# A change to a kernel

A Trainium2 kernel in Tile for eight cores. Each change is traced through the code before it is run; then its result is given, and at the end why.

## The inputs

From the reference program:

~~~python
D_MODEL = 1024
BATCH = 1
SEQ = 2048
DEPTH = 1
HEAD_DIM = 64
GLA_WIDTH = 3 * D_MODEL // 8
HGRN_WIDTH = 3 * D_MODEL // 8
MLSTM_WIDTH = D_MODEL - GLA_WIDTH - HGRN_WIDTH
GLA_HEADS = GLA_WIDTH // HEAD_DIM
GLA_DK = HEAD_DIM // 2
GLA_GATE_RANK = 16
GLA_GATE_TAU = 16.0
HGRN_HEADS = HGRN_WIDTH // HEAD_DIM
HGRN_DK = HEAD_DIM
MLSTM_HEADS = MLSTM_WIDTH // HEAD_DIM
MLSTM_CONV = 4
D_FF = 4 * D_MODEL
CHUNK = 64
EPS = 1e-6
IN_SPLITS = (GLA_HEADS * GLA_DK, GLA_HEADS * GLA_DK, GLA_WIDTH, GLA_GATE_RANK, GLA_WIDTH,
             HGRN_HEADS * HGRN_DK, HGRN_HEADS * HGRN_DK, HGRN_WIDTH, HGRN_WIDTH,
             2 * MLSTM_WIDTH, MLSTM_WIDTH, MLSTM_HEADS, MLSTM_HEADS, MLSTM_WIDTH)
D_IN = sum(IN_SPLITS)
IN_OFFSETS = tuple(int(o) for o in np.cumsum(IN_SPLITS)[:-1])
kernel_name = 'hybrid_gla_hgrn2_mlstm_adaln_trunk'
_first_inputs = setup_float32
_narrow_inputs = setup_float32
~~~

The reference program's inputs, by name, type and shape, before any split over the cores:

~~~text
x: bfloat16 [1, 2048, 1024]
c: bfloat16 [1, 1024]
w_ada: bfloat16 [1, 1024, 6144]
b_ada: bfloat16 [1, 6144]
norm_mix: bfloat16 [1, 1024]
norm_mlp: bfloat16 [1, 1024]
w_in: bfloat16 [1, 1024, 3736]
gla_w_gate: bfloat16 [1, 16, 192]
gla_b_gate: bfloat16 [1, 192]
gla_norm: bfloat16 [1, 64]
hgrn_lb_logits: bfloat16 [1, 384]
hgrn_norm: bfloat16 [1, 64]
mlstm_conv: bfloat16 [1, 4, 512]
mlstm_gate_b: bfloat16 [1, 8]
mlstm_norm: bfloat16 [1, 256]
w_out: bfloat16 [1, 1024, 1024]
w_ff1: bfloat16 [1, 1024, 4096]
w_ff2: bfloat16 [1, 4096, 1024]
final_norm: bfloat16 [1024]
~~~

## The kernel

This version passes the check below. Parts that the changes do not touch are left out, as marked.

~~~python
import ml_dtypes
import numpy as np
from concourse import bass, mybir
A = mybir.AluOpType
AF = mybir.ActivationFunctionType
AX = mybir.AxisListType
BF = mybir.dt.bfloat16
F32 = mybir.dt.float32
U16 = mybir.dt.uint16
NCORE = 8
T = 256
EPS = 1e-6
PAYW = 514
PIECES = ((0, 2), (64, 2), (128, 4), (160, 4), (192, 4), (224, 4))
BFN = ml_dtypes.bfloat16
def input_shard_spec():
    ax = ("core_a", "core_b", "hbm")
    return {"w_ada": (None, ax, None), "c": (None, ax)}
def _tables():
    p = np.arange(128)
    ident = np.eye(128, dtype=np.float32)
    ii = np.arange(32)[None, :]
    jj = (p % 32)[:, None]
    lv = [jj == ii]
    for l in range(5):
        B = 1 << l
# ... lines 27 to 50 left out
def kernel(tc, ins, outs):
    nc = tc.nc
    V, S, G, PE = nc.vector, nc.scalar, nc.gpsimd, nc.tensor
# ... lines 54 to 62 left out
    def link(a, b, cls):
        tc.add_manual_dep(a.ins, b.ins.name, mybir.DependencyInfo(cls, mybir.DependencyReason.DATA), reason="order")
    def dep(a, b):
        link(a, b, mybir.DependencyClass.Sync)
    def order(a, b):
        link(a, b, mybir.DependencyClass.NoSync)
    phase = [None, []]
    def act(*a, **k):
        i = S.activation(*a, **k)
        if phase[0] is not None:
            order(i, phase[0])
        phase[1].append(i)
        return i
    def table(name):
        t = S.preload_act_table_set(name)
        for i in phase[1]:
            order(t, i)
        phase[0], phase[1] = t, []
    loads = []
    def wload(dst, src, after=None):
        i = nc.sync.dma_start(out=dst, in_=src)
        if len(loads) >= 3:
            dep(i, loads[-3])
        if after is not None:
            dep(i, after)
        loads.append(i)
        return i
    with tc.sbuf_pool(name="wts", bufs=10) as wp, tc.sbuf_pool(name="per", bufs=1) as per, \
            tc.psum_pool(name="psz", bufs=4) as pz, tc.psum_pool(name="pss", bufs=1) as pss:
        def zt(shape=(128, 512), dt=F32):
            return pz.tile(list(shape), dt, name="z", tag="z")
        def st(g, shape=(128, 2, 512), dt=F32):
            return pss.tile(list(shape), dt, name=f"sc{g}", tag=f"sc{g}")
        def wtile(cols):
            return wp.tile([128, 8, cols], BF, name="w", tag="w")
        mg1 = per.tile([128, 8, 16], F32, name="mg1")
        mg2 = per.tile([128, 8, 32], F32, name="mg2")
        gsc = per.tile([128, 8, 16], F32, name="gsc")
        gath32 = per.tile([128, 8, PAYW // 2], F32, name="gath")
# ... lines 102 to 104 left out
        def gather(dst, src, s):
            inc = mcc.remote_dma_broadcast_einops(dst, src, remote_sem=msem[s], repeat="R p f -> S p R f")
            mcc.wait_inc(msem[s], inc, acquire=[dst])
        cb = per.tile([128, 1], BF, name="cb")
        idb = per.tile([128, 128], BF, name="idb")
        R0 = per.tile([64, 128], BF, name="R0")
        R1 = per.tile([16, 128], BF, name="R1")
        big = per.tile([128, 324], BF, name="big")
        small = per.tile([4, 388], F32, name="small")
        negb = per.tile([68, 512], BF, name="negb")
        cm = per.tile([128, 24], F32, name="cm")
        wgp = per.tile([17, 6, 64], BF, name="wgp")
        gb0 = per.tile([4, 2], BF, name="gb0")
        wg = per.tile([128, 8, 96], BF, name="wg")
        xtm = per.tile([128, 2, 1024], BF, name="xtm")
# ... lines 120 to 130 left out
        xh = ep.tile([3, 1024], BF, name="xh")
# ... lines 132 to 140 left out
        onesb = per.tile([128, 128], BF, name="onesb")
        onesf = per.tile([128, 256], F32, name="onesf")
        epst = per.tile([128, 1], F32, name="epst")
# ... lines 144 to 146 left out
        gl = per.tile([17, T], BF, name="gl")
        GT = per.tile([96, T], F32, name="GT")
        Lh = per.tile([68, T], BF, name="Lh")
        acc = [per.tile([128, 2, 6, 32], BF, name=f"acc{g}") for g in range(2)]
# ... lines 151 to 155 left out
        ST = [per.tile([128, 2, 6, 128], BF, name=f"ST{g}") for g in range(2)]
        for g in range(2):
            G.memset(ST[g][:], 0.0)
        Q0 = per.tile([128, 3, T], BF, name="q0", tag="q0")
        K0 = per.tile([128, 3, T], BF, name="k0", tag="k0")
        sgc = per.tile([128, 1], F32, name="sgc")
        cond = per.tile([128, 1], BF, name="cond")
# ... lines 163 to 170 left out
        def modpart(w, n, nm, s):
            p = zt()
            for u in range(n):
                mm_i = PE.matmul(p[:, u:u + 1], w[:, u * 128:(u + 1) * 128], cond[:], start=True, stop=True, skip_group_check=True)
            ml = per.tile([128, n], F32, name=nm + "l")
            mg = (mg1, mg2)[s]
            fin = V.tensor_copy(ml[:], p[:, 0:n])
            if steps:
                order(fin, list(steps.values())[-1])
            gather(mg[:], ml[:], s)
            return mg, fin, mm_i
        mg1, mod1, mod1m = modpart(ada1f, 16, "m1", 0)
        def wcols(a, b, after=None):
            t = wtile(b - a)
            wload(t[:, 0:4, :], w_in[:, 0:4, a:b], after)
            wload(t[:, 4:8, :], w_in[:, 4:8, a:b], after)
            return t
# ... lines 188 to 203 left out
        ada2 = wp.tile([128, 8, 512], BF, name="w", tag="w")
# ... lines 205 to 215 left out
        col0 = per.tile([128, 64], F32, name="col0")
# ... lines 217 to 219 left out
        col1 = per.tile([128, 16], F32, name="col1")
# ... lines 221 to 226 left out
        W = 260
        hT = per.tile([128, 8, W], BF, name="hT", tag="hT")
        V.memset(hT[:, :, 0:1], 0.0)
        ssh = ep.tile([3, 1], F32, name="ssh")
        jk = ep.tile([128, 1024], BF, name="jk")
        jk2 = ep.tile([128, 1024], BF, name="jk2")
        jkh = ep.tile([3, 1024], BF, name="jkh")
        xs = ep.tile([128, 2, 1024], BF, name="xs")
        xhs = ep.tile([3, 1024], BF, name="xhs")
        xsum = [ep.tile([128, 2], F32, name=f"xsum{a}") for a in range(2)]
# ... lines 237 to 241 left out
        slot = [(0, 0), (0, 1), (0, 2), (0, 3), (1, 0), (2, 0), (2, 1), (2, 2)]
# ... lines 243 to 248 left out
        mod1s = per.tile([128, 16], F32, name="mod1s")
# ... lines 250 to 252 left out
        gs1 = per.tile([128, 8], F32, name="gs1")
# ... lines 254 to 260 left out
        idf = per.tile([128, 128], F32, name="idf")
        V.tensor_copy(idf[:], idb[:])
        lvm = per.tile([128, 6, 32], U16, name="lvm")
        lv_i = V.tensor_copy(lvm[:], big[:, 0:192].rearrange("p (a b) -> p a b", b=32))
        caus = big[:, 192:320]
        oneh = per.tile([128, 4], F32, name="oneh")
# ... lines 267 to 276 left out
        hh0 = ep.tile([128, 8, 3], F32, name="hh0")
# ... lines 278 to 282 left out
        Q = [Q0, mp.tile([128, 3, T], BF, name="q1", tag="q1")]
        K = [K0, mp.tile([128, 3, T], BF, name="k1", tag="k1")]
        F = [mp.tile([128, 3, T], F32, name=f"f{g}", tag=f"f{g}") for g in range(2)]
        Fb = [mp.tile([128, 3, T], BF, name=f"fb{g}", tag=f"fb{g}") for g in range(2)]
        S01 = [None, None]
        pay32 = mp.tile([128, PAYW // 2], F32, name="pay")
        scal = mp.tile([128, 16], F32, name="scal")
        gb = mp.tile([4, 2], F32, name="gb")
        V.tensor_copy(gb[:], gb0[:])
        V.memset(scal[:], 0.0)
        def perm(x):
            return x.rearrange("p (w c) -> p c w", c=8)
        def nat(x):
            return x.rearrange("p (c w) -> p c w", c=8)
        def zchan(ps, w, c0, m, n0=4, n=T, after=None):
            for k in range(8):
                i = PE.matmul(ps, w[:, k, c0:c0 + m], hT[:, k, n0:n0 + n], start=(k == 0), stop=(k == 7))
                if k == 0 and after is not None:
                    order(i, after)
            return i
# ... lines 303 to 305 left out
        mi4 = mp.tile([4, T], F32, name="mi4", tag="mi4")
        mf4 = mp.tile([4, T], F32, name="mf4", tag="mf4")
        l4 = mp.tile([4, T], F32, name="l4", tag="l4")
        m4 = mp.tile([4, T], F32, name="m4", tag="m4")
        b4 = mp.tile([4, T], F32, name="b4", tag="b4")
        V.tensor_scalar(mf4[:], pg[64:68, 0:T], gb[:, 1:2], None, A.add)
        V.tensor_scalar(mi4[:], pg[32:36, 0:T], gb[:, 0:1], None, A.add)
        ga = mp.tile([128, 3, T], F32, name="ga", tag="ga")
# ... lines 314 to 351 left out
        def st2():
            turn[0] ^= 1
            return st(turn[0])
        def blk(x, g, t, r, c):
            return perm(x[g][r, t, :])[:, c, :]
        def tchain(g):
            t32, tb = F[g], Fb[g]
            Tl[g], Tb[g] = [], []
            for l in range(8):
# ... lines 361 to 363 left out
                tn = mp.tile([128, 3, n], F32, name=f"T{g}{l}")
# ... lines 365 to 371 left out
                if l < 4:
                    tb = mp.tile([128, 3, n], BF, name=f"Tb{g}{l}")
                    S.activation(tb[:], tn[:], AF.Copy)
            Tl[g].append(t32)
        def unit32(g, lvl):
            u = st2()
            for t in range(3):
                for a in range(2):
                    for c in range(4):
                        for par in range(2):
                            r = slice(par * 64, par * 64 + 64)
                            x = (t * 2 + a) * 32
                            PE.matmul(u[c * 32:c * 32 + 32, par, x:x + 32], blk(K, g, t, r, a * 4 + c), blk(Q, g, t, r, a * 4 + c),
                                      start=True, stop=True, skip_group_check=True, tile_position=(par * 64, c * 32))
            return lambda: V.copy_predicated(acc[g][:], lvm[:, lvl:lvl + 1, :].unsqueeze(1).to_broadcast([128, 2, 6, 32]),
                                             u[:, :, 0:192].rearrange("p b (x i) -> p b x i", i=32))
        def advance(g, l):
            q, k, t32 = Q[g], K[g], Tl[g][l]
            B = 1 << l
            if l < 5:
# ... lines 392 to 398 left out
                else:
                    qn = mp.tile([128, 3, T], BF, name=f"qn{g}")
                    kn = mp.tile([128, 3, T], BF, name=f"kn{g}")
# ... lines 402 to 418 left out
        def tree(g, room):
# ... lines 420 to 424 left out
            for l in range(8):
                if l < 5:
                    fin = unit32(g, l + 1)
                elif l == 5:
                    u = st2()
                    for t in range(3):
                        for a in range(2):
                            for c in range(2):
                                for par in range(2):
                                    r = slice(par * 64, par * 64 + 64)
                                    x = (t * 2 + a) * 32
                                    PE.matmul(u[c * 64:c * 64 + 32, par, x:x + 32], K[g][r, t, a * 128 + c * 64:a * 128 + c * 64 + 32], Q[g][r, t, a * 128 + c * 64 + 32:a * 128 + c * 64 + 64],
                                              start=True, stop=True, skip_group_check=True, tile_position=(par * 64, c * 64))
                    def fin(u=u):
                        for c in range(2):
                            S.activation(ST[g][c * 64:c * 64 + 32, :, :, c * 64 + 32:c * 64 + 64],
                                         u[c * 64:c * 64 + 32, :, 0:192].rearrange("p b (x i) -> p b x i", i=32), AF.Copy)
                        for c in range(4):
                            r = slice(c * 32, c * 32 + 32)
                            G.tensor_copy(ST[g][r, :, :, c * 32:c * 32 + 32], acc[g][r])
                elif l == 6:
                    u = st2()
                    for t in range(3):
                        for a in range(2):
                            for par in range(2):
                                r = slice(par * 64, par * 64 + 64)
                                x = (t * 2 + a) * 64
                                PE.matmul(u[0:64, par, x:x + 64], K[g][r, t, a * 128:a * 128 + 64], Q[g][r, t, a * 128 + 64:a * 128 + 128],
                                          start=True, stop=True, skip_group_check=True, tile_position=(par * 64, 0))
                    def fin(u=u):
                        S.activation(ST[g][0:64, :, :, 64:128], u[0:64, :, 0:384].rearrange("p b (x i) -> p b x i", i=64), AF.Copy)
                else:
                    u = st2()
                    for t in range(3):
                        for par in range(2):
                            r = slice(par * 64, par * 64 + 64)
                            PE.matmul(u[:, par, t * 128:t * 128 + 128], K[g][r, t, 0:128], Q[g][r, t, 128:256],
                                      start=True, stop=True, skip_group_check=True, tile_position=(par * 64, 0))
                    def fin(u=u):
                        S01[g] = mp.tile([128, 2, 3, 128], BF, name=f"S01{g}", tag=f"fb{g}")
                        S.activation(S01[g][:], u[:, :, 0:384].rearrange("p b (t i) -> p b t i", i=128), AF.Copy)
# ... lines 466 to 479 left out
        sg = mp.tile([128, 3, T], BF, name="sg", tag="sg")
        zq = mp.tile([128, 4, W], BF, name="zq", tag="zq")
        vt = mp.tile([128, 2, 768], BF, name="vt")
        vm = mp.tile([128, 2, 4, 65], BF, name="vm")
        gate = mp.tile([128, 2, 1024], BF, name="gate")
        V.memset(vm[:, :, :, 64:65], 1.0)
        qkm = mp.tile([128, 4, T], BF, name="qkm")
        sgm = mp.tile([128, 4, T], BF, name="sgm", tag="sgm")
        cdg = per.tile([128, 16, 128], BF, name="cdg", tag="cdg")
        for j in range(16):
            G.tensor_scalar(cdg[:, j, :], idb[:], col1[:, c_conv + j:c_conv + j + 1], None, A.mult)
        sel = small[:, 0:256].rearrange("k (i p) -> k i p", i=2)
        one4 = small[:, 256:384]
# ... lines 493 to 496 left out
        lend = mp.tile([128, 4], F32, name="lend")
        colT = mp.tile([128, 2, 96], F32, name="colT")
        wk = mp.tile([128, 2, 4], F32, name="wk")
        mod2s = per.tile([128, 32], F32, name="mod2s")
        gs2 = per.tile([128, 8], F32, name="gs2")
        g1, sh2, sc2, g2 = [mod2s[:, i * 8:(i + 1) * 8] for i in range(4)]
        box = {}
        def zchang(ps, w, c0, m, n0=4, n=T):
            for k in range(8):
                PE.matmul(ps, w[:, k, c0:c0 + m], hT[:, k, n0:n0 + n], start=(k == 0), stop=(k == 7))
                yield 1
        def ztokg(us, a, parts):
            for k in range(8):
                for u, (w, c0, n) in zip(us, parts):
                    PE.matmul(u[:, 0:n], hT[:, k, 4 + a * 128:132 + a * 128], w[:, k, c0:c0 + n], start=(k == 0), stop=(k == 7))
                    yield n / 256
        def ztok(a, parts):
            us = [zt() for _ in parts]
            for _ in ztokg(us, a, parts):
                pass
            return us
        def kt_t(g):
            kt = per.tile([128, 2, 384], BF, name="kt0", tag="q0")
            tp = zt((128, 1024), BF)
            for a in range(2):
                for t in range(3):
                    PE.transpose(tp[:, (a * 3 + t) * 128:(a * 3 + t + 1) * 128], K[g][:, t, a * 128:(a + 1) * 128], idb[:])
            S.activation(kt[:].rearrange("p a f -> p (a f)"), tp[:, 0:768], AF.Copy)
            return kt
        kt1 = []
        def kt_half(a):
            if not kt1:
                kt1.append(mp.tile([128, 2, 384], BF, name="kt1", tag="q1"))
            tp = zt((128, 1024), BF)
            for t in range(3):
                PE.transpose(tp[:, t * 128:(t + 1) * 128], K[1][:, t, a * 128:(a + 1) * 128], idb[:])
            S.activation(kt1[0][:, a, :], tp[:, 0:384], AF.Copy)
        def endstate(g, kt):
            up = zt()
            for t in range(3):
                for a in (1, 0):
                    PE.matmul(up[:, t * 128:t * 128 + 128], kt[:, a, t * 128:(t + 1) * 128],
                              vt[:, a, g * 384 + t * 128:g * 384 + (t + 1) * 128], start=(a == 1), stop=(a == 0), skip_group_check=True)
            for par in range(2):
                r = slice(par * 64, par * 64 + 64)
                box["payu"] = V.tensor_copy(payu[r, g], up[r, 0:384].rearrange("p (t v) -> p t v", v=128)[:, :, par * 64:par * 64 + 64])
        def mlstm_scan():
            order(V.tensor_tensor_scan(b4[:], onesf[0:4, :], m4[:], 0.0, A.mult, A.add), list(steps.values())[-1])
            g4 = GT[0:4, :]
            G.tensor_tensor(g4, mi4[:], b4[:], A.subtract)
            G.tensor_copy(GT[64:68, :], b4[:])
        def mlstm_max():
            L4 = mp.tile([4, T], F32, name="L4", tag="mf4")
            order(V.tensor_tensor_scan(L4[:], onesf[0:4, :], GT[0:4, :], -1e30, A.mult, A.max), list(steps.values())[-1])
            G.tensor_copy(GT[32:36, :], L4[:])
            last = mp.tile([4, 2], F32, name="last")
            V.tensor_copy(last[:, 0:1], L4[:, 255:256])
            V.tensor_copy(last[:, 1:2], b4[:, 255:256])
            ldg = mp.tile([4, 4], F32, name="ldg")
            V.tensor_scalar(ldg[:], id4, last[:, 0:1], None, A.mult)
            box["last"], box["ldg"], box["L4"] = last, ldg, L4
        def mlstm_cols():
            last, ldg, L4 = box["last"], box["ldg"], box["L4"]
            p = zt()
            for i in range(2):
                PE.matmul(p[:, 2 * i:2 * i + 2], sel[:, i, :], last[:], start=True, stop=True, skip_group_check=True)
            PE.matmul(p[:, 4:8], one4, ldg[:], start=True, stop=True, skip_group_check=True)
            for a in range(2):
                PE.transpose(p[:, 16 + a * 96:16 + (a + 1) * 96], GT[:, a * 128:(a + 1) * 128], idf[0:96, 0:96])
            V.tensor_copy(scal[:, 6:10], p[:, 0:4])
            V.tensor_copy(lend[:], p[:, 4:8])
            V.tensor_copy(colT[:].rearrange("p a f -> p (a f)"), p[:, 16:208])
            V.tensor_tensor(wk[:], colT[:, :, 0:4], lend[:].unsqueeze(1).to_broadcast([128, 2, 4]), A.subtract)
            for g in range(2):
                G.tensor_copy(scal[:, g * 3:g * 3 + 3], Tl[g][8][:, :, 0])
            gather(gsc[:], scal[:], 2)
            r1 = mp.tile([4, T], F32, name="r1", tag="l4")
            h1 = mp.tile([4, T], BF, name="h1")
            G.tensor_copy(Lh[0:4, :], L4[:])
            G.tensor_tensor(r1[:], L4[:], Lh[0:4, :], A.subtract)
            G.tensor_copy(h1[:], r1[:])
            G.tensor_copy(Lh[32:36, :], h1[:])
            G.tensor_tensor(r1[:], r1[:], h1[:], A.subtract)
            G.tensor_copy(Lh[64:68, :], r1[:])
        def mod2():
            V.tensor_reduce(mod2s[:], box["mg2"][:].rearrange("p r u -> p u r"), AX.X, A.add)
            V.tensor_tensor(mod2s[:], mod2s[:], col0[:, 16:48], A.add)
            V.scalar_tensor_tensor(gs2[:], sc2, 1.0, col0[:, 56:64], A.add, A.mult)
        s12 = mp.tile([128, 3, 2, 4], F32, name="s12")
        def zqg(ch, edge=True):
            for i in ch:
                p = zt()
                yield from zchang(p[:, 0:W], w_mqk, i * 128, 128, 0, W)
                S.activation(zq[:, i, :], p[:, 0:W], AF.Copy)
            if edge:
                zq_edge(ch)
        def zq_edge(ch):
            return V.tensor_scalar(zq[:, ch[0]:ch[1] + 1, 0:4], zq[:, ch[0]:ch[1] + 1, 0:4], cm[:, 0:1], None, A.mult)
        def convg(ch, behind=None):
            for i in ch:
# ... lines 597 to 607 left out
        def rowdiag(vec, gd, after=None):
            gd_i = G.tensor_tensor(gd[:], idb[:].unsqueeze(1).to_broadcast([128, 8, 128]), vec.unsqueeze(2).to_broadcast([128, 8, 128]), A.mult)
            if after is not None:
                order(gd_i, after)
        def rowbc(dst, gd, ps=False):
            for h in range(2):
                u = (zt() if ps else st(0)[:, 0, :])
                for k in range(4):
                    PE.matmul(u[:, k * 128:k * 128 + 128], onesb[:], gd[:, h * 4 + k, :], start=True, stop=True, skip_group_check=True)
                S.activation(dst[:, h * 512:(h + 1) * 512], u, AF.Copy)
        g1b = per.tile([128, 1024], BF, name="g1b", tag="g1b")
        g2b = per.tile([128, 1024], BF, name="g2b")
        gath = gath32[:].bitcast(BF)
        wo = []
        w_out = ins["w_out"][0, :, :].rearrange("(k p) f -> p k f", p=128)
        def scale_wo(c, eng, ks, after=None, behind=None):
            for k in ks:
                i = eng.tensor_tensor(wo[c][:, k, :], wo[c][:, k, :], g1b[:, c * 512:(c + 1) * 512], A.mult)
                if after is not None:
                    dep(i, after)
                if behind is not None:
                    order(i, behind)
            return i
        def between():
            yield from zchang(hf[3], w_hq, 0, 128)
            for i in range(3):
                act(perm(F[1][:, i, :]), nat(hf[i]), AF.Sigmoid)
                act(perm(K[1][:, i, :]), nat(hf[i]), AF.Sigmoid, scale=-1.0)
            order(G.tensor_scalar(m4[:], mf4[:], 0.0, None, A.min), tlast[0])
            G.tensor_tensor(m4[:], m4[:], l4[:], A.subtract)
            act(sg[:, 0, :], hf[3], AF.Sigmoid)
# ... lines 639 to 658 left out
            gd = mp.tile([128, 8, 128], BF, name="gd", tag="mixT")
# ... lines 660 to 664 left out
            wks = mp.tile([128, 2, 2, 4], F32, name="wks")
# ... lines 666 to 678 left out
            for a in range(2):
                for i in range(2):
                    PE.transpose(tp[:, a * 256 + i * 128:a * 256 + i * 128 + 128], qkm[:, 2 + i, a * 128:(a + 1) * 128], idb[:])
            ktm = mp.tile([128, 2, 256], BF, name="ktm")
            V.tensor_tensor(ktm[:].rearrange("p a (h f) -> p (a h) f", f=64), tp[:, 0:512].rearrange("p (x f) -> p x f", f=64),
# ... lines 684 to 686 left out
            for i in range(2):
                for a in range(2):
                    PE.matmul(p[:, i * 130:(i + 1) * 130], ktm[:, a, i * 128:(i + 1) * 128],
                              vm[:, a, 2 * i:2 * i + 2, :].rearrange("p h f -> p (h f)"), start=(a == 0), stop=(a == 1), skip_group_check=True)
            for par in range(2):
                r = slice(par * 64, par * 64 + 64)
                paym_i = S.activation(paym[r], p[r, 0:260].rearrange("p (i f) -> p i f", f=130)[:, :, par * 65:par * 65 + 65], AF.Copy)
        gain = g2b
        def gates_s(a, behind):
            us = [zt(), zt(), zt()]
            yield from ztokg(us, a, [(w_gg, 0, 384), (w_ho, 0, 384), (w_m, 264, 256)])
            for i, n in ((0, 384), (1, 384), (2, 256)):
                act(gate[:, a, i * 384:i * 384 + n], us[i][:, 0:n], AF.Sigmoid)
            order(V.tensor_tensor(gate[:, a, 0:384], us[0][:, 0:384], gate[:, a, 0:384], A.mult), behind)
            V.tensor_tensor(gate[:, a, :], gate[:, a, :], gain[:], A.mult)
        def after():
            rowbc(g1b, box["gd"], True)
            nc.sync.dma_start(out=gain[:, 0:384].rearrange("p (h f) -> p h f", f=64), in_=ins["gla_norm"][0:1, :].unsqueeze(1).to_broadcast([128, 6, 64]))
            nc.sync.dma_start(out=gain[:, 384:768].rearrange("p (h f) -> p h f", f=64), in_=ins["hgrn_norm"][0:1, :].unsqueeze(1).to_broadcast([128, 6, 64]))
            nc.sync.dma_start(out=gain[:, 768:1024], in_=ins["mlstm_norm"][0:1, :].to_broadcast([128, 256]))
            for c in range(2):
                t = wtile(512)
                wload(t[:, 0:4, :], w_out[:, 0:4, c * 512:(c + 1) * 512])
                wload(t[:, 4:8, :], w_out[:, 4:8, c * 512:(c + 1) * 512])
                wo.append(t)
            yield from zqg((0, 1), False)
            p = zt()
            PE.matmul(p[:, 0:4], onesf[:, 0:128], r4[:].rearrange("p i s -> p (i s)"), start=True, stop=True)
            Mr = mp.tile([128, 4], F32, name="Mr")
            V.tensor_copy(Mr[:], p[:, 0:4])
            Mb = Mr[:].unsqueeze(1).to_broadcast([128, 2, 4])
            Gt = mp.tile([128, 2, 4], F32, name="Gt")
            V.tensor_tensor(Gt[:], colT[:, :, 32:36], Mb, A.max)
            V.tensor_tensor(s12[:, 0], colT[:, :, 32:36], Gt[:], A.subtract)
            V.tensor_tensor(s12[:, 1], Mb, Gt[:], A.subtract)
            V.scalar_tensor_tensor(s12[:, 2], colT[:, :, 64:68], -1.0, Gt[:], A.mult, A.subtract)
            V.tensor_scalar(s12[:, 2], s12[:, 2], 80.0, None, A.min)
            order(zq_edge((0, 1)), scale_wo(0, V, range(4), None, r4_i))
            gather(gath32[:], pay32[:], 3)
# ... lines 726 to 729 left out
            tU = mp.tile([128, 7, 64, 6], BF, name="tU")
            for r0, r1_ in ((0, 3), (3, 5), (5, 7)):
                tU_i = V.tensor_tensor(tU[:, r0:r1_], gath[:, r0:r1_, 0:384].rearrange("p r (v t) -> p r v t", t=6),
                                       Wb[:, r0:r1_].unsqueeze(2).to_broadcast([128, r1_ - r0, 64, 6]), A.mult)
            tM = mp.tile([128, 7, 65, 2], BF, name="tM")
            tU_i = V.tensor_tensor(tM[:], gath[:, 0:7, 384:514].rearrange("p r (f i) -> p r f i", i=2),
                                   erb[:, 0:7, :].unsqueeze(2).to_broadcast([128, 7, 65, 2]), A.mult)
            box["tU"] = tU_i
            box["tt"] = tU, tM
            yield from gates_s(0, tU_i)
            yield from convg((0, 1), tU_i)
        filler = between()
        def fill(room):
            while room > 0:
                c = next(filler, None)
                if c is None:
                    return
                room -= c
        t0, t1 = tree(0, 6), tree(1, 8)
# ... lines 749 to 761 left out
        Ac = mp.tile([128, 3, 12, 6], F32, name="Ac")
        bt = mp.tile([128, 3, 12, 2], F32, name="bt")
# ... lines 764 to 775 left out
        er = mp.tile([128, 8, 2], F32, name="er")
        tot = mp.tile([128, 2], F32, name="tot")
        Min = mp.tile([128, 2], F32, name="Min")
        V.tensor_tensor(er[:], bt[:, 2, 0:8], bt[:, 2, 4:12], A.add)
        Wb = mp.tile([128, 7, 6], BF, name="Wb")
        suf = mp.tile([128, 7, 6], F32, name="suf")
# ... lines 782 to 787 left out
        V.tensor_reduce(Min[:], er[:].rearrange("p r i -> p i r"), AX.X, A.max)
        V.tensor_tensor(Min[:], Min[:], tot[:], A.max)
        V.tensor_tensor(er[:], er[:], Min[:].unsqueeze(1).to_broadcast([128, 8, 2]), A.subtract)
        r4 = mp.tile([128, 2, 2], F32, name="r4")
        r4_i = V.tensor_tensor(r4[:], Min[:].unsqueeze(2).to_broadcast([128, 2, 2]), oneh[:].rearrange("p (i s) -> p i s", s=2), A.mult)
        erb = mp.tile([128, 8, 2], BF, name="erb")
        ers = mp.tile([128, 2, 8, 2], F32, name="ers")
        act(ers[:, 0], er[:], AF.Sigmoid)
        act(ers[:, 1], er[:], AF.Sigmoid, scale=-1.0)
        V.reciprocal(ers[:, 1], ers[:, 1])
        V.tensor_tensor(erb[:], ers[:, 0], ers[:, 1], A.mult)
        for _ in after():
            pass
        tU_i = box["tU"]
        tU, tM = box["tt"]
        table("natural_log_exp_and_others")
        act(s12[:], s12[:], AF.Exp)
        Wm = mp.tile([128, 4, 384], BF, name="Wm")
        for h in range(4):
            if h % 2 == 0:
                pw = st(h // 2)
            p = pw[:, h % 2, :]
            nh = negb[:, h * 128:(h + 1) * 128]
            PE.matmul(p[:, 0:128], nh, Lh[:, 0:128], start=True, stop=False, skip_group_check=True)
            PE.matmul(p[:, 0:128], idb[:], caus, start=False, stop=True, skip_group_check=True)
            PE.matmul(p[:, 128:256], nh, Lh[:, 128:256], start=True, stop=True, skip_group_check=True)
            PE.matmul(p[:, 256:384], nh, Lh[:, 128:256], start=True, stop=False, skip_group_check=True)
            PE.matmul(p[:, 256:384], idb[:], caus, start=False, stop=True, skip_group_check=True)
            act(Wm[:, h, 0:256], p[:, 0:256], AF.Exp, bias=colT[:, 0, h:h + 1])
            act(Wm[:, h, 256:384], p[:, 256:384], AF.Exp, bias=colT[:, 1, h:h + 1])
        SB = mp.tile([128, 6, 128], BF, name="SB", tag="sg")
        CB = mp.tile([128, 2, 130], BF, name="CB")
        G.memset(SB[:], 0.0)
        G.memset(CB[:], 0.0)
        up = zt()
        upm = zt()
        for r in range(7):
            PE.matmul(up[:, 0:384], idb[:], tU[:, r].rearrange("p v t -> p (v t)"), start=(r == 0), stop=(r == 6))
        for r in range(7):
            PE.matmul(upm[:, 0:130], idb[:], tM[:, r].rearrange("p f i -> p (f i)"), start=(r == 0), stop=(r == 6))
        for par in range(2):
            r = slice(par * 64, par * 64 + 64)
            V.tensor_copy(SB[r, :, par * 64:par * 64 + 64], up[r, 0:384].rearrange("p (v t) -> p t v", t=6))
            S.activation(CB[r, :, par * 65:par * 65 + 65], upm[r, 0:130].rearrange("p (f i) -> p i f", i=2), AF.Copy)
        Pm = mp.tile([128, 4, 384], BF, name="Pm", tag="ga")
        for i in range(2):
            u = st(i)
            for par in range(2):
                r = slice(par * 64, par * 64 + 64)
                PE.matmul(u[:, par, 0:256], qkm[r, 2 + i, 0:128], qkm[r, i, :], start=True, stop=True, skip_group_check=True, tile_position=(par * 64, 0))
                PE.matmul(u[:, par, 256:384], qkm[r, 2 + i, 128:256], qkm[r, i, 128:256], start=True, stop=True, skip_group_check=True, tile_position=(par * 64, 0))
            pm_i = V.tensor_tensor(Pm[:, 2 * i:2 * i + 2, :], u[:, :, 0:384], Wm[:, 2 * i:2 * i + 2, :], A.mult)
            order(pm_i, tU_i)
        os_, om0s, om1s = [], [], []
        for a in range(2):
            o = st(a)
            for t in range(6):
                g, cc0 = t // 3, (t % 3) * 128
                for par in range(2):
                    dst = o[:, g, cc0 + par * 64:cc0 + par * 64 + 64]
                    vs = slice(t * 128 + par * 64, t * 128 + par * 64 + 64)
                    PE.matmul(dst, ST[g][:, par, (t % 3) * 2 + a, :], vt[:, a, vs], start=(t % 3 == 0 and par == 0), stop=False, skip_group_check=True)
                    if a == 1:
                        PE.matmul(dst, S01[g][:, par, t % 3, :], vt[:, 0, vs], start=False, stop=False, skip_group_check=True)
            os_.append(o)
        sge, guz = [None, None], [None, None]
        def gates_z(a):
            sge[a] = per.tile([128, 1024], F32, name="sge", tag="cdg")
            u = ztok(a, [(w_gg, 0, 384), (w_ho, 0, 384)])
            guz[a] = u[0]
            u += ztok(a, [(w_m, 264, 256)])
            return [act(sge[a][:, i * 384:i * 384 + n], u[i][:, 0:n], AF.Exp, scale=-1.0) for i, n in ((0, 384), (1, 384), (2, 256))]
        def gates_f(a, eng):
            e = sge[a]
            order(eng.tensor_scalar(e[:], e[:], 1e18, None, A.min), tU_i)
            l = act(e[:], e[:], AF.Ln, bias=1.0)
            s = act(gate[:, a, :], e[:], AF.Exp, scale=-1.0)
            m = V.tensor_tensor(gate[:, a, 0:384], guz[a][:, 0:384], gate[:, a, 0:384], A.mult)
            return [l, s], [m, eng.tensor_tensor(gate[:, a, :], gate[:, a, :], gain[:], A.mult)]
        f1 = []
        w_f1 = ins["w_ff1"][0, :, :].rearrange("(k p) f -> p k f", p=128)
        for c in range(8):
            t = wtile(512)
            wload(t[:, 0:4, :], w_f1[:, 0:4, c * 512:(c + 1) * 512], tU_i if c == 2 else None)
            wload(t[:, 4:8, :], w_f1[:, 4:8, c * 512:(c + 1) * 512])
            f1.append(t)
        f2 = []
        w_f2 = ins["w_ff2"][0, :, :].rearrange("(k p) f -> p k f", p=128)
        for c in range(8):
            t = wp.tile([128, 4, 1024], BF, name="w", tag="w")
            wload(t[:, 0:2, :], w_f2[:, c * 4:c * 4 + 2, :])
            wload(t[:, 2:4, :], w_f2[:, c * 4 + 2:c * 4 + 4, :])
            f2.append(t)
        for a in range(2):
            om0 = zt()
            for h in range(4):
                PE.matmul(om0[:, h * 65:h * 65 + 65], Pm[:, h, a * 128:a * 128 + 128], vm[:, 0, h, :], start=(h == 0), stop=(a == 0), skip_group_check=True)
                if a == 1:
                    PE.matmul(om0[:, h * 65:h * 65 + 65], Pm[:, h, 256:384], vm[:, 1, h, :], start=False, stop=True, skip_group_check=True)
            om0s.append(om0)
        mixT = mp.tile([128, 8, T], BF, name="mixT", tag="mixT")
        x2p = [per.tile([128, 1024 // ng], BF, name=f"x2p{n}") for n, (t0, ng) in enumerate(PIECES)]
        x2n = per.tile([128, 2, 1024], BF, name="x2n", tag="cdg")
        for a in range(2):
            for t in range(6):
                PE.matmul(os_[a][:, t // 3, (t % 3) * 128:(t % 3) * 128 + 128], Q[t // 3][:, t % 3, a * 128:(a + 1) * 128], SB[:, t, :],
                          start=False, stop=True, skip_group_check=True)
            om1 = zt()
            for i in range(2):
                PE.matmul(om1[:, i * 130:(i + 1) * 130], qkm[:, i, a * 128:(a + 1) * 128], CB[:, i, :], start=True, stop=True, skip_group_check=True)
            om1s.append(om1)
        y, sqo, rr, hm, hi_, dn, mu, hc, sqm = [[None, None] for _ in range(9)]
        line, aline = [tU_i], []
        def dve(i):
            order(i, line[-1])
            line.append(i)
        def sc(i):
            if aline:
                order(i, aline[-1])
            aline.append(i)
        for a in range(2):
            y[a] = mp.tile([128, 1024], BF, name="y", tag=f"f{a}")
            sqo[a] = (mp if a else per).tile([128, 2, 384], BF, name="sqo", tag=f"k{a}")
            rr[a] = mp.tile([128, 16], F32, name=f"rr{a}")
            hm[a] = mp.tile([128, 4, 65], F32, name="hm", tag=("mi4", "m4")[a])
            hi_[a] = mp.tile([128, 4, 65], F32, name="hi", tag=("b4", "l4")[a])
            dn[a] = mp.tile([128, 4], F32, name=f"dn{a}")
            mu[a] = mp.tile([128, 4], F32, name=f"mu{a}")
            hc[a] = mp.tile([128, 4, 64], F32, name=f"hc{a}")
            sqm[a] = mp.tile([128, 4, 64], BF, name=f"sqm{a}")
            sc(act(sqo[a][:], os_[a][:, :, 0:384], AF.Square))
            dve(V.tensor_tensor(hm[a][:], om0s[a][:, 0:260].rearrange("p (h f) -> p h f", f=65), s12[:, 0, a, :].unsqueeze(2).to_broadcast([128, 4, 65]), A.mult))
        def inter(a):
            dve(V.tensor_tensor(hi_[a][:], om1s[a][:, 0:260].rearrange("p (h f) -> p h f", f=65), s12[:, 1, a, :].unsqueeze(2).to_broadcast([128, 4, 65]), A.mult))
            G.tensor_tensor(hm[a][:], hm[a][:], hi_[a][:], A.add)
        def sums(a):
            dve(V.tensor_reduce(rr[a][:, 0:12], sqo[a][:].rearrange("p g (h f) -> p (g h) f", f=64), AX.X, A.add))
            sc(act(rr[a][:, 0:12], rr[a][:, 0:12], AF.Ln, scale=1.0 / 64, bias=epst[:]))
            sc(act(rr[a][:, 0:12], rr[a][:, 0:12], AF.Exp, scale=-0.5))
        def means(a):
            dve(V.tensor_reduce(mu[a][:], hm[a][:, :, 0:64], AX.X, A.add))
            G.tensor_scalar(mu[a][:], mu[a][:], 1.0 / 64, None, A.mult)
            G.tensor_tensor(hc[a][:], hm[a][:, :, 0:64], mu[a][:].unsqueeze(2).to_broadcast([128, 4, 64]), A.subtract)
            sc(act(sqm[a][:], hc[a][:], AF.Square))
        def tmix(a, h):
            tp = st(a, (128, 4, 128), BF)
            for k in range(4):
                PE.transpose(tp[:, k, :], y[a][:, (h * 4 + k) * 128:(h * 4 + k + 1) * 128], idb[:])
            sc(S.activation(mixT[:, h * 4:h * 4 + 4, a * 128:(a + 1) * 128], tp[:], AF.Copy))
        def scaled(a):
            dve(V.tensor_tensor(y[a][:, 0:768].rearrange("p (g h f) -> p g h f", g=2, f=64), os_[a][:, :, 0:384].rearrange("p g (h f) -> p g h f", f=64),
                                rr[a][:, 0:12].rearrange("p (g h) -> p g h", g=2).unsqueeze(3).to_broadcast([128, 2, 6, 64]), A.mult))
            dve(V.tensor_tensor(y[a][:, 0:768], y[a][:, 0:768], gate[:, a, 0:768], A.mult))
            tmix(a, 0)
        def denom(a):
            dve(V.scalar_tensor_tensor(dn[a][:], hm[a][:, :, 64], -1.0, hm[a][:, :, 64], A.mult, A.max))
            dve(V.tensor_tensor(dn[a][:], dn[a][:], s12[:, 2, a, :], A.max))
            dve(V.reciprocal(dn[a][:], dn[a][:]))
        def var(a):
            rm = rr[a][:, 12:16]
            dve(V.tensor_reduce(rm, sqm[a][:], AX.X, A.add))
            dve(V.tensor_tensor(rm, rm, dn[a][:], A.mult))
            dve(V.tensor_tensor(rm, rm, dn[a][:], A.mult))
            sc(act(rm, rm, AF.Ln, scale=1.0 / 64, bias=epst[:]))
            sc(act(rm, rm, AF.Exp, scale=-0.5))
        def lnorm(a):
            rm = rr[a][:, 12:16]
            dve(V.tensor_tensor(rm, rm, dn[a][:], A.mult))
            dve(V.tensor_tensor(y[a][:, 768:1024].rearrange("p (h f) -> p h f", f=64), hc[a][:], rm.unsqueeze(2).to_broadcast([128, 4, 64]), A.mult))
            dve(V.tensor_tensor(y[a][:, 768:1024], y[a][:, 768:1024], gate[:, a, 768:1024], A.mult))
            tmix(a, 1)
        us = [None, None]
        hT2 = per.tile([128, 8, T], BF, name="hT2", tag="hT")
        def project(a, ks):
            if us[a] is None:
                us[a] = [zt(), zt()]
                for hf in range(2):
                    PE.matmul(us[a][hf][:], idb[:], xtm[:, a, hf * 512:(hf + 1) * 512], start=True, stop=False)
            for hf in range(2):
                for k in ks:
                    PE.matmul(us[a][hf][:], mixT[:, k, a * 128:(a + 1) * 128], wo[hf][:, k, :], start=False, stop=(k == 7))
        def norm2(a):
            u = us[a]
            ss2 = per.tile([128, 2], F32, name=f"ss2{a}")
            jk3 = per.tile([128, 2, 512], BF, name="jk3", tag="g1b")
            act(jk3[:, 0, :], u[0][:], AF.Square, accum_out=ss2[:, 0:1])
            act(jk3[:, 1, :], u[1][:], AF.Square, accum_out=ss2[:, 1:2])
            dve(V.tensor_tensor(ss2[:, 0:1], ss2[:, 0:1], ss2[:, 1:2], A.add))
            act(ss2[:, 0:1], ss2[:, 0:1], AF.Ln, scale=1.0 / 1024, bias=epst[:])
            act(ss2[:, 0:1], ss2[:, 0:1], AF.Exp, scale=-0.5)
            dve(V.tensor_scalar(x2n[:, a, 0:512], u[0][:], ss2[:, 0:1], None, A.mult))
            act(x2n[:, a, 512:1024], u[1][:], AF.Copy, scale=ss2[:, 0:1])
            for k in range(8):
                PE.transpose(tp2[k // 4][:, k % 4, a * 128:(a + 1) * 128], x2n[:, a, k * 128:(k + 1) * 128], idb[:])
        def modulate(a):
            c = slice(a * 128, (a + 1) * 128)
            for k in range(4):
                dve(V.tensor_scalar(hT2[:, k, c], tp2[0][:, k, c], gs2[:, k:k + 1], sh2[:, k:k + 1], A.mult, A.add))
                last = act(hT2[:, k + 4, c], tp2[1][:, k, c], AF.Identity, scale=gs2[:, k + 4:k + 5], bias=sh2[:, k + 4:k + 5])
            return last
        def keep(a, after):
            for n, (t0, ng) in enumerate(PIECES):
                if t0 // 128 == a:
                    nt, w = 128 // ng, 1024 // ng
                    for q in range(ng):
                        hf, c0 = q * w // 512, q * w % 512
                        src, dst = us[a][hf][t0 % 128:t0 % 128 + nt, c0:c0 + w], x2p[n][q * nt:(q + 1) * nt, :]
                        if hf == 0:
                            dve(V.tensor_copy(dst, src))
                        else:
                            order(act(dst, src, AF.Copy), after)
        inter(0)
        inter(1)
        sums(0)
        means(0)
        means(1)
        gz1 = gates_z(1)
        sc(gz1[0])
        scaled(0)
        sc(gz1[1])
        sc(gz1[2])
        gl1, gm1 = gates_f(1, V)
        project(0, range(0, 4))
        denom(0)
        var(0)
        for i in gl1:
            sc(i)
        sums(1)
        lnorm(0)
        project(0, range(4, 8))
        dve(gm1[0])
        denom(1)
        var(1)
        scaled(1)
        lnorm(1)
        tp2 = [st(s, (128, 4, 256), BF) for s in range(2)]
        norm2(0)
        project(1, range(0, 8))
        mid.__exit__(None, None, None)
        late = tc.sbuf_pool(name="late", bufs=1, reuse_waits="tile")
        lp = late.__enter__()
        aT = lp.tile([128, 32, T], BF, name="aT")
        def ff1(m0, nb, c0, c1):
            u = zt()
            n = c1 - c0
            for s in range(nb):
                m = m0 + s
                for k in range(8):
                    PE.matmul(u[:, s * n:(s + 1) * n], f1[m // 4][:, k, (m % 4) * 128:(m % 4) * 128 + 128], hT2[:, k, c0:c1], start=(k == 0), stop=(k == 7), skip_group_check=True)
            fv = lp.tile([128, 512], BF, name="fv", bufs=3)
            S.activation(fv[:], u[:], AF.Relu)
            fvv = fv[:].rearrange("p (a t) -> p a t", t=n)
            V.tensor_tensor(aT[:, m0:m0 + nb, c0:c1], fvv, fvv, A.mult)
        NH = 2
        m0 = modulate(0)
        keep(0, m0)
        for g in range(NH):
            ff1(g * 4, 4, 0, 128)
        norm2(1)
        m1 = modulate(1)
        keep(1, m1)
        for g in range(NH):
            ff1(g * 4, 4, 128, 256)
        for m in range(NH * 4, 32, 2):
            ff1(m, 2, 0, T)
            if m == 16:
                gd2 = lp.tile([128, 8, 128], BF, name="gd2")
# ... lines 1055 to 1057 left out
        for ng in sorted({ng for _, ng in PIECES}):
            nt, w = 128 // ng, 1024 // ng
            fnp = lp.tile([128, w], BF, name=f"fnp{ng}")
            g2p = lp.tile([128, w], BF, name=f"g2p{ng}")
# ... lines 1062 to 1065 left out
            pr = lp.tile([128, 128], F32, name=f"pair{ng}")
            nc.sync.dma_start(out=pr[:], in_=pairs_t[ng // 2 - 1, :, :])
            pair[ng] = (fnp, g2p, pr)
        gps = [lp.tile([128, 8, 1024 // ng], BF, name=f"gp{n}") for n, (_, ng) in enumerate(PIECES)]
# ... lines 1070 to 1072 left out
        def send(n, src):
            inc = occ.remote_dma_broadcast_einops(gps[n][:], src, remote_sem=osem[n], repeat="R p f -> S p R f")
            occ.wait_inc(osem[n], inc, acquire=[gps[n][:]])
        orows = out[0, :, :].rearrange("(r q) f -> q r f", q=T)
        def finish_piece(n, x3p, sp):
            t0, ng = PIECES[n]
            nt, w = 128 // ng, 1024 // ng
            fnp, g2p, pr = pair[ng]
            pp = st(n % 2)
            PE.matmul(pp[:, 0, 0:1], pr[:], sp[:], start=True, stop=True)
            rp = lp.tile([128, 1], F32, name="rp", bufs=2)
            act(rp[:], pp[:, 0, 0:1], AF.Ln, scale=1.0 / 1024, bias=epst[:])
            act(rp[:], rp[:], AF.Exp, scale=-0.5)
            yp = lp.tile([128, w], BF, name=f"yp{ng}", bufs=2)
            y_i = V.scalar_tensor_tensor(yp[:], x3p[:], rp[:], fnp[:], A.mult, A.mult)
            gp = gps[n]
            send(n, yp[:])
            for q in range(ng):
                nc.sync.dma_start(out=orows[t0:t0 + nt, :, q * w:(q + 1) * w], in_=gp[q * nt:(q + 1) * nt])
            return y_i
        pend = None
        for n, (t0, ng) in enumerate(PIECES):
# ... lines 1095 to 1097 left out
            for k in range(32):
                for q in range(ng):
                    PE.matmul(u[q * nt:(q + 1) * nt, 0:w], aT[:, k, t0:t0 + nt], f2[k // 4][:, k % 4, q * w:(q + 1) * w],
                              start=(k == 0), stop=(k == 31), skip_group_check=True, tile_position=(0, q * nt))
                if pend is not None and k == {(2, 2): 10, (2, 4): 20, (4, 4): 13}[PIECES[n - 1][1], ng]:
                    y_i = finish_piece(*pend)
            x3p = lp.tile([128, w], F32, name=f"x3p{ng}", bufs=2)
            jkp = lp.tile([128, w], BF, name=f"jkp{ng}", bufs=2)
            sp = lp.tile([128, 1], F32, name="sp", bufs=2)
# ... lines 1107 to 1116 left out
~~~

## The check

Each version is built for the chip and then run in the instruction-level simulator with its race detector on. The run must end, and the outputs must be finite and agree with the reference within bounds. A version can fail by a data race, a semaphore race, a deadlock, NaN or inf, wrong values, a read of memory that it has not written, or a refusal by the build. The simulator fills memory that was never written with NaN and refuses most reads of bytes that still belong to an earlier tile. Tile gives a tile its slot at its first write; tiles of one tag take their slots in the order in which the code first writes them, while other ready work may be reordered; a deadlock over slots is found when the kernel is built.

## Change 1, to the kernel above

~~~diff
--- before.py
+++ after.py
@@ -803,18 +803,19 @@
         table("natural_log_exp_and_others")
         act(s12[:], s12[:], AF.Exp)
         Wm = mp.tile([128, 4, 384], BF, name="Wm")
-        for h in range(4):
-            if h % 2 == 0:
-                pw = st(h // 2)
-            p = pw[:, h % 2, :]
-            nh = negb[:, h * 128:(h + 1) * 128]
-            PE.matmul(p[:, 0:128], nh, Lh[:, 0:128], start=True, stop=False, skip_group_check=True)
-            PE.matmul(p[:, 0:128], idb[:], caus, start=False, stop=True, skip_group_check=True)
-            PE.matmul(p[:, 128:256], nh, Lh[:, 128:256], start=True, stop=True, skip_group_check=True)
-            PE.matmul(p[:, 256:384], nh, Lh[:, 128:256], start=True, stop=False, skip_group_check=True)
-            PE.matmul(p[:, 256:384], idb[:], caus, start=False, stop=True, skip_group_check=True)
-            act(Wm[:, h, 0:256], p[:, 0:256], AF.Exp, bias=colT[:, 0, h:h + 1])
-            act(Wm[:, h, 256:384], p[:, 256:384], AF.Exp, bias=colT[:, 1, h:h + 1])
+        for g in range(2):
+            pw = st(g)
+            for h in range(2 * g, 2 * g + 2):
+                p = pw[:, h % 2, :]
+                nh = negb[:, h * 128:(h + 1) * 128]
+                PE.matmul(p[:, 0:128], nh, Lh[:, 0:128], start=True, stop=False, skip_group_check=True)
+                PE.matmul(p[:, 0:128], idb[:], caus, start=False, stop=True, skip_group_check=True)
+                PE.matmul(p[:, 128:256], nh, Lh[:, 128:256], start=True, stop=True, skip_group_check=True)
+                PE.matmul(p[:, 256:384], nh, Lh[:, 128:256], start=True, stop=False, skip_group_check=True)
+                PE.matmul(p[:, 256:384], idb[:], caus, start=False, stop=True, skip_group_check=True)
+            for h in range(2 * g, 2 * g + 2):
+                act(Wm[:, h, 0:256], pw[:, h % 2, 0:256], AF.Exp, bias=colT[:, 0, h:h + 1])
+                act(Wm[:, h, 256:384], pw[:, h % 2, 256:384], AF.Exp, bias=colT[:, 1, h:h + 1])
         SB = mp.tile([128, 6, 128], BF, name="SB", tag="sg")
         CB = mp.tile([128, 2, 130], BF, name="CB")
         G.memset(SB[:], 0.0)
@@ -857,13 +858,15 @@
             guz[a] = u[0]
             u += ztok(a, [(w_m, 264, 256)])
             return [act(sge[a][:, i * 384:i * 384 + n], u[i][:, 0:n], AF.Exp, scale=-1.0) for i, n in ((0, 384), (1, 384), (2, 256))]
-        def gates_f(a, eng):
+        def gates_f(a):
             e = sge[a]
-            order(eng.tensor_scalar(e[:], e[:], 1e18, None, A.min), tU_i)
+            dve(V.tensor_scalar(e[:], e[:], 1e18, None, A.min))
             l = act(e[:], e[:], AF.Ln, bias=1.0)
             s = act(gate[:, a, :], e[:], AF.Exp, scale=-1.0)
             m = V.tensor_tensor(gate[:, a, 0:384], guz[a][:, 0:384], gate[:, a, 0:384], A.mult)
-            return [l, s], [m, eng.tensor_tensor(gate[:, a, :], gate[:, a, :], gain[:], A.mult)]
+            for c0, c1 in ((384, 1024), (0, 384)):
+                G.tensor_tensor(gate[:, a, c0:c1], gate[:, a, c0:c1], gain[:, c0:c1], A.mult)
+            return [l, s], m
         f1 = []
         w_f1 = ins["w_ff1"][0, :, :].rearrange("(k p) f -> p k f", p=128)
         for c in range(8):
@@ -916,6 +919,7 @@
             hc[a] = mp.tile([128, 4, 64], F32, name=f"hc{a}")
             sqm[a] = mp.tile([128, 4, 64], BF, name=f"sqm{a}")
             sc(act(sqo[a][:], os_[a][:, :, 0:384], AF.Square))
+        def into(a):
             dve(V.tensor_tensor(hm[a][:], om0s[a][:, 0:260].rearrange("p (h f) -> p h f", f=65), s12[:, 0, a, :].unsqueeze(2).to_broadcast([128, 4, 65]), A.mult))
         def inter(a):
             dve(V.tensor_tensor(hi_[a][:], om1s[a][:, 0:260].rearrange("p (h f) -> p h f", f=65), s12[:, 1, a, :].unsqueeze(2).to_broadcast([128, 4, 65]), A.mult))
@@ -996,32 +1000,36 @@
                             dve(V.tensor_copy(dst, src))
                         else:
                             order(act(dst, src, AF.Copy), after)
+        tp2 = None
+        sums(0)
+        into(0)
         inter(0)
+        into(1)
         inter(1)
-        sums(0)
         means(0)
-        means(1)
         gz1 = gates_z(1)
         sc(gz1[0])
         scaled(0)
         sc(gz1[1])
         sc(gz1[2])
-        gl1, gm1 = gates_f(1, V)
         project(0, range(0, 4))
         denom(0)
         var(0)
-        for i in gl1:
-            sc(i)
         sums(1)
         lnorm(0)
         project(0, range(4, 8))
-        dve(gm1[0])
+        gl1, gm1 = gates_f(1)
+        for i in gl1:
+            sc(i)
+        means(1)
         denom(1)
         var(1)
+        dve(gm1)
         scaled(1)
+        tp2 = st(0, (128, 2, 4, 256), BF)
+        tp2 = [tp2[:, 0], tp2[:, 1]]
+        norm2(0)
         lnorm(1)
-        tp2 = [st(s, (128, 4, 256), BF) for s in range(2)]
-        norm2(0)
         project(1, range(0, 8))
         mid.__exit__(None, None, None)
         late = tc.sbuf_pool(name="late", bufs=1, reuse_waits="tile")
~~~

### Trace

1. The hunks, in the diff's order.
 - Hunk 1: the `Wm` loop becomes `g` outer and `h` inner. All ten matmuls of a pair now precede its four Exps. Tags `sc0`/`sc1`.
 - Hunk 2: `gates_f` loses `eng`. The clamp of `e` joins the `dve` line, the gain product moves to two GpSimd instructions, and the return becomes `[l, s], m`.
 - Hunk 3: the product of `om0s[a]` into `hm[a]` leaves the allocation loop and becomes `into(a)`.
 - Hunk 4: the calls are reordered. `sums(0)` comes first, and `gates_f(1)`, `means(1)` and `dve(gm1)` come later. `norm2(0)` now precedes `lnorm(1)`. `tp2` becomes one tile of tag `sc0`, shape (128, 2, 4, 256) BF, in place of one tile in each of `sc0` and `sc1`.

2. Hunk 1, first trip g=0: `pw = st(0)` is 2×512 fp32, 4096 bytes, two banks. h=0 uses bank 0 and h=1 bank 1. g=1 takes `st(1)` with h=2 and h=3, so `negb`, `colT` and `Wm` indices match the old ones.
 Could a later `start=True` spoil a partial sum? In one bank the order is 0:128 start, 0:128 add of `caus`, 128:256 start, 256:384 start, 256:384 add. Each start falls after the earlier group is complete. The Trainium skill's PSUM page says that `first_mm` clears bits over the bank but not data, so finished columns stay. h=1's start touches only its own bank. The Exps read columns 0:256 and 256:384, all written. The loop leaves `g` at 1; no later function printed reads `g`, and the output loop assigns `g, cc0` itself. This closes.

3. Hunk 2, names. `dve` is defined further down than `gates_f`, both inside `kernel`. The only call, `gates_f(1)`, comes after `def dve`, so the closure is filled. `gl1, gm1 = gates_f(1)` matches the return, and `dve(gm1)` passes an instruction, not a list.

4. Hunk 2, data. `e` is `sge[1]`, written in full by three Exps: 0:384, 384:768, 768:1024. The clamp, Ln and Exp follow by read-after-write. `s` writes `gate[:, 1, :]` whole; `m` multiplies 0:384 by `guz[1]`; GpSimd then multiplies 384:1024 and 0:384 by the same columns of `gain`.
 Together the ranges are 0:1024 with no overlap, so each column gets the gain once. `gate` and `gain` are read by GpSimd as SBUF operands; `gain` is `g2b` of pool `per`, BF, and the PSUM operand stays on VectorE in `m`, its only PSUM input. `scaled(1)` reads `gate[:, 1, 0:768]` and `lnorm(1)` reads 768:1024, both traced after the GpSimd writes, so Tile orders them. `gain` was loaded in `after()`.

5. Is there a cycle through `m`? It is traced in `gates_f`, yet `dve(gm1)` links it after the last VectorE instruction of `var(1)`, traced later. That needs `sqm[1]`, from `hc[1]`, from GpSimd's `mu[1]` and subtract in `means(1)`, which are traced after GpSimd's product over 0:384, and that product waits for `m`.
 In pure trace order on the GpSimd queue this would be a loop: product(0:384) → `m` → `var(1)` → `sqm[1]` → `hc[1]`, behind the product. But no edge joins `means(1)` to the product: they touch `mu`/`hc`/`hm` against `gate`/`gain`. The scheduler places ready work, and the product is not ready until `m` is placed, so `means(1)` goes ahead. The dependency graph itself is acyclic: `m` needs `s` and `guz`; `var(1)` needs neither the product nor `m`. If dependencies on `gate` were whole-tile, product(384:1024) would only gain a wait on `m`, again no cycle. This closes on the graph.

6. The two hand-made chains against each other.
 - VectorE: sums0, into0, inter0, into1, inter1, means0, scaled0, denom0, var0, sums1, lnorm0, clamp, means1, denom1, var1, `m`, scaled1, norm2(0), lnorm1.
 - ScalarE: sqo0, sqo1, rr0, sqm0, gz[0], tmix(0,0), gz[1], gz[2], rm0, rr1, tmix(0,1), Ln, Exp of the gates, sqm1, rm1, tmix(1,0), tmix(1,1).
 Going through in pairs: scaled0 needs rr0, earlier. lnorm0 needs rm0. Gate Ln needs the clamp, which follows lnorm0; tmix(0,1) also needs only lnorm0. sqm1 stands behind the gate Exp, which needs only the clamp. `m` needs the gate Exp. scaled1 needs rr1. norm2(0)'s Squares need `project(0, ...)`, hence tmix(0,0) and tmix(0,1), both earlier. No edge points back.

7. Hunk 3 and the `z` slots. `z` has four: `up`, `upm`, two `om0`, then two `om1` in the slots of `up` and `upm`. The three gate tiles of `gates_z(1)` need `om0`/`om1` read out, which `into` and `inter` do before any later dependency. Now `into(0)` follows `sums(0)`, which needs `sqo[0]`, which needs `os_[0]` with its `SB` matmuls; those need `up` copied but no slot of `om0`. So no loop.
 Next `us[0]` takes two: the fourth slot and one freed by gz[1] or gz[2]. `us[1]` needs two: the remaining free one and that of `guz[1]`, freed by `m`. `m` does not need `project(1)`. The `ff1` tiles follow `keep(0)`, which frees `us[0]`. Closes.
 `hm[a]` is still written before its readers: `into(a)` precedes `inter(a)`'s GpSimd add, and its tags `mi4`/`m4` get no other first write between.

8. `tp2`: 2·4·256·2 = 4096 bytes, exactly the `sc0` slot; `tp2[:, 0]` is bank 0 and `tp2[:, 1]` bank 1, 2048 bytes each, so no transpose crosses a bank. First writes of `sc0` run os_[0], tmix(0,0), tmix(0,1), tp2; of `sc1`, os_[1], tmix(1,0), tmix(1,1). tp2 waits only for the copy of tmix(0,1), finished early.
 Could `norm2(0)` before `lnorm(1)` clash? `tmix(1,1)` lies in `sc1`, so no. `norm2` and `modulate` see the list, since it is assigned before the first call. `modulate` reads bank 0 on VectorE and bank 1 on ScalarE; `norm2(1)` writes the other columns after `modulate(0)` in the trace, and Tile serializes accesses of one bank within a tensor. All transposes are of 128 BF columns, even runs on 4-byte boundaries, as the skill's PSUM page requires. The next printed user of `sc0`, `finish_piece`, comes after `modulate(1)`.

9. `x2n` shares tag `cdg` with `sge`. Its first write in `norm2(0)` follows `sge`'s last read, the gate Exp, and that Exp does not wait for `norm2`. `jk3` is in tag `g1b`, last read by the `wo` scaling, which does not depend on `norm2`. `mid.__exit__` still follows every `mid` access, `lnorm(1)` included.

10. Weighing. No fault stands. The riskiest new access is GpSimd's product over `gate[:, 1, 0:384]` behind the back-linked `m`; it closes because `means(1)` shares no operand with it, so ready GpSimd work is placed first. The remaining doubt is the scheduler's handling of that link. The forecast is a pass.

Verdict before the run: it passes the check (chance of passing: 87 in 100).

### Result

The version passed the check.

## Why change 1 passed

A near version deadlocked:

~~~text
concourse.bass_interp.DeadlockException: Deadlock detected!
Tile w_1846 (needed by I-1847, InstDMACopy from kernel.py::83) is waiting for a slot of tag 'w' (without tag= or offset=, a tile's tag is its name) of pool 'wts' (bufs=10); all of that tag's slots are held by w_1607, w_1610, w_1822, w_1825, w_1828, w_1831, w_1834, w_1837, w_1840, w_1843.
Tile sc1_2071 (needed by I-2072, InstMatmult from kernel.py::938) is waiting for a slot of tag 'sc1' (without tag= or offset=, a tile's tag is its name) of pool 'pss' (bufs=1); all of that tag's slots are held by sc1_2050.
If the tiles on a line above must be live at the same time, raise bufs= for their tag or give some of them another tag.
[cut]
~~~

From that version to this one (the hunks that bear on the fault; one other is left out):

~~~diff
--- before.py
+++ after.py
@@ -1026,5 +1027,6 @@
         dve(gm1)
         scaled(1)
-        tp2 = [st(s, (128, 4, 256), BF) for s in range(2)]
+        tp2 = st(0, (128, 2, 4, 256), BF)
+        tp2 = [tp2[:, 0], tp2[:, 1]]
         norm2(0)
         lnorm(1)
~~~

The place most easily broken is `norm2(0)` moving ahead of `lnorm(1)`. `tp2` is written by `norm2(0)` and `norm2(1)` and read last in `modulate(1)`. `norm2(1)` needs `project(1, range(0, 8))`, whose k = 4 to 7 need the `mixT` that `tmix(1, 1)` writes inside `lnorm(1)`. `tmix(1, 1)` takes `sc1`, which has one slot.

`tp2 = st(0, (128, 2, 4, 256), BF)` puts both halves in `sc0`: 2·4·256·2 = 4096 bytes, two whole banks. The earlier `sc0` tile, `tmix(0, 1)`, ends with its copy, and `sc1` stays free.

The near version's `tp2 = [st(s, (128, 4, 256), BF) for s in range(2)]` placed the second half in `sc1`, first written before `tmix(1, 1)`. The message has `sc1_2071`, for an InstMatmult, waiting on `sc1_2050`: `tmix(1, 1)` waiting on `tp2[1]`, which could not end before it. The numbers fit: after `tp2[1]` come the 17 tiles and instructions of `norm2(0)` and three VectorE instructions of `lnorm(1)`, so the tile of `tmix(1, 1)` is 21 further on and its first transpose is 2072. The `w` line likely follows from this: two `wo` tiles and eight `f1` tiles hold all ten slots.

The kernel before the change had the same two-tile `tp2`, but `lnorm(1)` preceded it. The rule that a slot goes at first write in code order comes from the stated check; that it is held until the tile's last access fits the message. The build found the cycle, so no program was run.

On a chip. No chip run of this version is shown, and a pass in the simulator leaves that open.

The trace in hindsight. Step 8 decided it: "`tmix(1,1)` lies in `sc1`, so no", with `tp2` recounted at 4096 bytes in `sc0`. Step 8 did not spell out the cycle that a `tp2` half in `sc1` would make. Step 9's remark that the `wo` scaling is the last reader of `g1b` rests partly on left-out lines, and step 5's claim that GpSimd's `means(1)` is placed ahead of the gain product was reasoning about the scheduler. The pass settles that doubt for this build: the linked `m` caused no deadlock.

To carry over. When a PSUM tile's first write is moved ahead of another tile of the same one-slot tag, check whether the first tile's last reader depends on the second tile's result; if it does, the slot is never freed.
